# A change to a kernel

A Trainium2 kernel in Tile. Each change is traced through the code before it is run; then its result is given, and at the end why.

## The inputs

From the reference program:

~~~python
D_MODEL = 1024
BATCH = 1
SEQ = 128
DEPTH = 4
DEC_BATCH = 1
DEC_SEQ = 256
PAST_LEN = 128
GRID_W = 64
N_MIXERS = 3
N_LRU_LAYERS = (DEPTH + 2) // 3
N_SC_LAYERS = (DEPTH + 1) // 3
N_POOL_LAYERS = DEPTH // 3
D_RNN = D_MODEL
N_LRU_BLOCKS = 16
LRU_BLOCK = D_RNN // N_LRU_BLOCKS
LRU_CONV_W = 4
LRU_PAD_L = 2
LRU_PAD_R = 1
LRU_C = 8.0
SC_CONV_W = 3
POOL_WINDOWS = (2, 4, 8, 16)
N_POOL_GROUPS = 4
POOL_GROUP = D_MODEL // N_POOL_GROUPS
D_FF = 4 * D_MODEL
ALPHA = (2.0 * DEPTH) ** 0.25
BETA = (8.0 * DEPTH) ** -0.25
LN_EPS = 1e-5
kernel_name = 'hybrid_rglru_shortconv_pool_diffusion_step'
_drawn_inputs = setup_inputs
def setup_inputs(seed: int = 0) -> dict:
    key = jax.random.key(seed)
    ks = jax.random.split(key, 32)
    f32 = jnp.float32
    def nrm(k, shape, s):
        return jax.random.normal(k, shape, f32) * s
    u = jax.random.uniform(ks[20], (N_LRU_LAYERS, 2, D_RNN), f32, minval=0.9, maxval=0.999)
    sig = u ** (1.0 / LRU_C)
    lam = jnp.log(sig) - jnp.log1p(-sig)
    return {
        'x_prompt': nrm(ks[0], (BATCH, SEQ, D_MODEL), 1.0),
        'x_sample': nrm(ks[1], (DEC_BATCH, DEC_SEQ, D_MODEL), 1.0),
        'state_lru': nrm(ks[2], (DEC_BATCH, N_LRU_LAYERS, 2, D_RNN), 0.5),
        'c': nrm(ks[3], (DEC_BATCH, D_MODEL), 1.0),
        'c_ctx': nrm(ks[4], (D_MODEL,), 1.0),
        'w_mod': nrm(ks[5], (DEPTH, D_MODEL, 6 * D_MODEL), D_MODEL ** -0.5),
        'b_mod': nrm(ks[6], (DEPTH, 6 * D_MODEL), 0.02),
        'ln_g': 1.0 + nrm(ks[7], (DEPTH, 2, D_MODEL), 0.02),
        'ln_b': nrm(ks[8], (DEPTH, 2, D_MODEL), 0.02),
        'mlp_w1': nrm(ks[9], (DEPTH, D_MODEL, D_FF), D_MODEL ** -0.5),
        'mlp_b1': nrm(ks[10], (DEPTH, D_FF), 0.02),
        'mlp_w2': nrm(ks[11], (DEPTH, D_FF, D_MODEL), BETA * D_FF ** -0.5),
        'mlp_b2': nrm(ks[12], (DEPTH, D_MODEL), 0.02),
        'lru_w_in': nrm(ks[13], (N_LRU_LAYERS, D_MODEL, 2 * D_RNN), D_MODEL ** -0.5),
        'lru_conv_w': nrm(ks[14], (N_LRU_LAYERS, LRU_CONV_W, D_RNN), LRU_CONV_W ** -0.5),
        'lru_conv_b': nrm(ks[15], (N_LRU_LAYERS, D_RNN), 0.02),
        'lru_w_a': nrm(ks[16], (N_LRU_LAYERS, 2, N_LRU_BLOCKS, LRU_BLOCK, LRU_BLOCK), LRU_BLOCK ** -0.5),
        'lru_b_a': nrm(ks[17], (N_LRU_LAYERS, 2, D_RNN), 0.02),
        'lru_w_x': nrm(ks[18], (N_LRU_LAYERS, 2, N_LRU_BLOCKS, LRU_BLOCK, LRU_BLOCK), LRU_BLOCK ** -0.5),
        'lru_b_x': nrm(ks[19], (N_LRU_LAYERS, 2, D_RNN), 0.02),
        'lru_lambda': lam,
        'lru_w_out': nrm(ks[21], (N_LRU_LAYERS, D_RNN, D_MODEL), BETA * D_RNN ** -0.5),
        'sc_w_in': nrm(ks[22], (N_SC_LAYERS, D_MODEL, 3 * D_MODEL), D_MODEL ** -0.5),
        'sc_conv_w': nrm(ks[23], (N_SC_LAYERS, SC_CONV_W, D_MODEL), SC_CONV_W ** -0.5),
        'sc_w_out': nrm(ks[24], (N_SC_LAYERS, D_MODEL, D_MODEL), BETA * D_MODEL ** -0.5),
        'pool_w': nrm(ks[25], (N_POOL_LAYERS, N_POOL_GROUPS, POOL_GROUP, POOL_GROUP), BETA * POOL_GROUP ** -0.5),
        'pool_scale': 1.0 + nrm(ks[26], (N_POOL_LAYERS, D_MODEL), 0.1),
    }
def setup_inputs(seed=0):
    import zlib
    import numpy as np
    out = dict(_drawn_inputs(seed))
    spreads = {}
    factors = {'mlp_b1': 4.834, 'mlp_b2': 3.475, 'lru_b_a': 8.0, 'lru_b_x': 8.0, 'pool_scale': 3.84}
    for name, (base, spread) in spreads.items():
        noise = np.random.default_rng([zlib.crc32(name.encode()), seed]).standard_normal(out[name].shape)
        drawn = base * np.exp(spread * noise) if base else spread * noise
        out[name] = __import__('jax').numpy.asarray(drawn.astype(out[name].dtype))
    for name, factor in factors.items():
        out[name] = (out[name] * factor).astype(out[name].dtype)
    return out
~~~

## The kernel

This version passes the check below. Parts that the changes do not touch are left out, as marked.

~~~python
import heapq
import math
from contextlib import ExitStack
import numpy as np
import concourse.bass as bass
import concourse.tile as tile
from concourse import mybir
from concourse._compat import with_exitstack
F32 = mybir.dt.float32
F32R = mybir.dt.float32r
I32 = mybir.dt.int32
AF = mybir.ActivationFunctionType
ALU = mybir.AluOpType
P = 128
D = 1024
C = D // P
DEPTH = 4
TP = 128
TS = 256
T = TP + TS
DFF = 4 * D
ALPHA = (2.0 * DEPTH) ** 0.25
LN_EPS = 1e-5
GRID_W = 64
WINDOWS = (2, 4, 8, 16)
CONDS = ((0, TP), (TP, T))
LG = 388
LB = 392
LRU_SEG = ((0, TP, 0), (TP + 3, TP + 3 + TS, TP))
SCB = T + 3
PG = T + 8
PBUF = T + 24
BLK = 16
def ktouter(ms, kts):
    return [(k, m) for k in kts for m in ms]
def mouter(ms, kts):
    return [(k, m) for m in ms for k in kts]
# ... lines 38 to 41 left out
ORD_LIN = ktouter([8, 9, 0, 1], K8) + mouter([10, 11, 2, 3, 12, 13, 4, 5, 14, 15, 6, 7], K8)
ORD_LOUT = (
# ... lines 44 to 51 left out
SC_M = [m for c in range(8) for m in (8 + c, 16 + c, c)]
ORD_SCIN = ktouter(SC_M[:4], K8) + mouter(SC_M[4:], K8)
ORD_OUT = mouter(range(8), K8)
ORD_POOL = [(2 * g + k, 2 * g + m) for g in range(4) for m in range(2) for k in range(2)]
PCOLS = {}
_n = 0
for _name, _w in (
# ... lines 59 to 70 left out
    ("lam", 2 * C * 2),
    ("edge", 2 * C * 2 * 3),
    ("h0b", 2 * C),
    ("scw", C * 3),
    ("psc", C * 2),
):
    PCOLS[_name] = (_n, _n + _w)
    _n += _w
NPAR = _n
NEARLY = PCOLS["pos"][1]
RAW_BUFS = 4
W_BUFS = 4
@with_exitstack
def backbone_kernel(ctx, tc, xT, inv, par, wmod0, wmod, w1, w2, lin, lgate, lout, scin, scout, poolw, y_out, st_out):
    nc = tc.nc
    act, vec, gp, pe = nc.scalar, nc.vector, nc.gpsimd, nc.tensor
    const = ctx.enter_context(tc.tile_pool(name="const", bufs=1))
    rawp = ctx.enter_context(tc.tile_pool(name="rawp", bufs=RAW_BUFS))
    wp = ctx.enter_context(tc.tile_pool(name="wp", bufs=W_BUFS))
    hidp = ctx.enter_context(tc.tile_pool(name="hidp", bufs=16))
    hp = ctx.enter_context(tc.tile_pool(name="hp", bufs=8))
    tmpp = ctx.enter_context(tc.tile_pool(name="tmpp", bufs=9))
    psp = ctx.enter_context(tc.tile_pool(name="psp", bufs=7, space=bass.MemoryType.PSUM))
    psg = ctx.enter_context(tc.tile_pool(name="psg", bufs=1, space=bass.MemoryType.PSUM))
    uid = [0]
    def nm(s):
        uid[0] += 1
        return f"{s}_{uid[0]}"
    def acc():
        return psp.tile([P, 512], F32, tag="acc", name=nm("acc"))
    def tmp(n=T):
        return tmpp.tile([P, LB], F32, tag="tmp", name=nm("tmp"))[:, :n]
    def cst(n, name, dt=F32):
        return const.tile([P, n], dt, tag=name, name=name)
    items = []
    def X(fn):
        items.append(("x", fn))
    def G(ap, fn):
        items.append(("g", ap, fn))
    def W(ap, tiles):
        raw = ["raw", ap, (len(tiles) + 7) // 8]
        for i in range(0, len(tiles), 8):
            items.append(("w", raw, i // 8, tiles[i : i + 8]))
    def SPLIT(*ks):
        items.append(("s", ks))
    tickno = [0]
    heap = []
    seq = [0]
    def defer(n, fn):
        seq[0] += 1
        heapq.heappush(heap, (tickno[0] + n, seq[0], fn))
    def tick():
        tickno[0] += 1
        while heap and heap[0][0] <= tickno[0]:
            heapq.heappop(heap)[2]()
    def flush():
        while heap:
            heapq.heappop(heap)[2]()
    def mm3(ps, hi, lo, xs, first, last, lazy=None):
        xhi, xlo = xs
        pe.matmul(ps, lhsT=hi, rhs=xhi, start=first, stop=False)
        pe.matmul(ps, lhsT=lo, rhs=xhi, start=False, stop=False)
        late = lambda: pe.matmul(ps, lhsT=hi, rhs=xlo, start=False, stop=last)
        if lazy is None:
            late()
        else:
            lazy.append(late)
    def linear(blocks, order, rhs, n, done, kt, wide=0):
        open_ = {}
        lazy, fin = [], []
        def make(i, k, m):
            def f(hi, lo):
                if m not in open_:
                    open_[m] = [acc(), 0]
                ps, cnt = open_[m]
                mm3(ps[:, :n], hi, lo, rhs(k), cnt == 0, cnt == kt - 1, lazy if i < wide else None)
                open_[m][1] += 1
                if cnt == kt - 1:
                    del open_[m]
                    fin.append((m, ps))
                if i >= wide or i % 4 == 3:
                    for g in lazy:
                        g()
                    lazy.clear()
                    for a in fin:
                        done(*a)
                    fin.clear()
            return f
        for i in range(0, len(order), BLK):
            W(blocks[i // BLK], [make(i + t, k, m) for t, (k, m) in enumerate(order[i : i + BLK])])
    def split_hi_lo(src, hi, lo, on_lo=None):
        act.activation(hi, src, AF.Copy)
        (on_lo or vec).tensor_tensor(lo, src, hi.bitcast(F32), op=ALU.subtract)
    par_e = cst(NEARLY, "par_e")
    par_t = cst(NPAR, "par")
    def pv(name):
        a, b = PCOLS[name]
        return par_t[:, a:b]
    ones_s = cst(P, "ones_s")
    ones_m = cst(P, "ones_m")
    sil = const.tile([P, C, 32], F32, tag="sil", name="sil")
    sth = cst(C * 2, "sth")
    ag = cst(DEPTH * 2 * C * 2, "ag")
    ab = cst(DEPTH * 2 * C * 2, "ab")
# ... lines 175 to 181 left out
    ssb = cst(T, "ssb")
    lruA, lruB = cst(2 * LB, "lruA"), cst(2 * LB, "lruB")
    Xt = [cst(T, f"X{c}") for c in range(C)]
    modT = {}
    comb = {}
    def lnv(t, l, j):
        o = (l * 2 + j) * C * 2
        return t[:, o : o + C * 2]
    def col(t, c, k):
        i = 2 * c + k
        return t[:, i : i + 1]
    def lru_col(t, j, c, d):
        i = (j * C + c) * 2 + d
        return t[:, i : i + 1]
# ... lines 196 to 200 left out
        vec.tensor_scalar(sth, sth, 1.0, 0.5, op0=ALU.add, op1=ALU.mult)
# ... lines 202 to 220 left out
        vec.tensor_tensor(y, y, lam, op=ALU.max)
        vec.tensor_scalar(y, y, 85.0, -1.0, op0=ALU.min, op1=ALU.mult)
        vec.tensor_scalar(n, y, 1.4426950408889634, mag, op0=ALU.mult, op1=ALU.add)
# ... lines 224 to 229 left out
        vec.tensor_scalar(e.bitcast(I32), n.bitcast(I32), 23, None, op0=ALU.logical_shift_left)
        stt(e, q, 1.0, e, op0=ALU.add, op1=ALU.mult)
        vec.tensor_scalar(q, e, 2.0, None, op0=ALU.add)
        vec.reciprocal(q, q)
        vec.tensor_tensor(r, e, q, op=ALU.mult)
        vec.tensor_tensor(s2, r, r, op=ALU.mult)
# ... lines 236 to 242 left out
        vec.tensor_scalar(c8q, y, 2.0, None, op0=ALU.mult)
    gps = [None]
    def gemv(l, u):
        def chunk(k):
            def f(raw):
                if k == 0:
                    gps[0] = psg.tile([P, 512], F32, tag="g", name=nm("g"))
                for j in range(4):
                    pe.matmul(
                        gps[0][32 * j : 32 * j + 32, :],
                        lhsT=sil[:, k, :],
                        rhs=raw[:, 512 * j : 512 * j + 512],
                        start=(k == 0),
                        stop=(k == C - 1),
                        tile_position=(0, 32 * j),
                    )
                if k == C - 1:
                    finish(l, u)
            return f
        return [(wmod[l, u, k], chunk(k)) for k in range(C)]
    def finish(l, u):
        m = const.tile([P, 32], F32, tag=f"m{l % 2}{u}", name=f"m{l}{u}")
# ... lines 265 to 276 left out
        def ct(s):
            return const.tile([P, n2], F32, tag=f"{s}{l % 2}", name=f"{s}{l}")
# ... lines 279 to 307 left out
    first_mod = const.tile([P, 32], F32, tag="m00", name="m00")
    first_ps = [None]
    def gemv_first(h):
        def chunk(k):
            def f(raw):
                if k == 0:
                    first_ps[0] = acc()
                for i in range(2):
                    for j in range(4):
                        pe.matmul(
                            first_ps[0][32 * j : 32 * j + 32, :256],
                            lhsT=sil[:, 2 * k + i, :],
                            rhs=raw[:, 1024 * i + 256 * j : 1024 * i + 256 * j + 256],
                            start=(k == 0 and i == 0),
                            stop=(k == 3 and i == 1),
                            tile_position=(0, 32 * j),
                        )
                if k == 3:
                    t = tmp(256)
                    vec.transpose(t, first_ps[0][:, :256])
                    sel = lambda x: x.rearrange("p (s c k) -> p s c k", s=2, k=2)[:, :, 4 * h : 4 * h + 4, :]
                    o = PCOLS["bmod0"][0]
                    vec.tensor_tensor(
                        sel(first_mod),
                        t.rearrange("p (s c k) -> p s c k", s=2, k=32)[:, :, :, 0:2],
                        sel(par_e[:, o : o + 32]),
                        op=ALU.add,
                    )
                    one = first_mod[:, 16 + 8 * h : 24 + 8 * h]
                    vec.tensor_scalar(one, one, 1.0, None, op0=ALU.add)
            return f
        return [(wmod0[h, k], chunk(k)) for k in range(4)]
    gq = []
    for l in range(DEPTH):
        for u in range(3):
            if l or u:
                gq.extend(gemv(l, u))
    gpos = [0]
    def GV(n):
        for _ in range(n):
            if gpos[0] < len(gq):
                G(*gq[gpos[0]])
                gpos[0] += 1
    def spread(start, n):
        n = min(n, len(gq) - gpos[0])
        body = items[start:]
        del items[start:]
        at = [(i + 1) * len(body) // (n + 1) for i in range(n)]
        for i, it in enumerate(body):
            while at and at[0] <= i:
                at.pop(0)
                GV(1)
            items.append(it)
        GV(len(at))
    hcur = {}
    def resid(c, ps, g, segs=((0, TP, 0), (TP, T, TP))):
        for k, (a, b, o) in enumerate(segs):
            n = b - a
            vec.scalar_tensor_tensor(
                Xt[c][:, o : o + n], ps[:, a:b], col(g, c, k), Xt[c][:, o : o + n], op0=ALU.mult, op1=ALU.add
            )
    def ln_evac(idx, segs=((0, TP, 0), (TP, T, TP)), s2eng=None):
        sq = {}
        held = []
        s2eng = s2eng or gp
        def done(c, ps):
            resid(c, ps, comb["g", idx], segs)
            if c == 0:
                def shift():
                    pss = acc()
                    pe.matmul(pss[:, :T], lhsT=ones_s, rhs=Xt[0], start=True, stop=True)
                    act.activation(ssb, pss[:, :T], AF.Copy)
                    for i in range(C):
                        gp.tensor_tensor(Xt[i], Xt[i], ssb, op=ALU.subtract)
                    sq[0] = tmp()
                    act.activation(sq[0], Xt[0], AF.Square)
                    for i in held:
                        stat(i)
                    held.clear()
                defer(3, shift)
            elif 0 in sq:
                stat(c)
            else:
                held.append(c)
        def stat(c):
            sq[c] = tmp()
            act.activation(sq[c], Xt[c], AF.Square)
            if c == 1:
                gp.tensor_tensor(s1t, Xt[0], Xt[1], op=ALU.add)
                s2eng.tensor_tensor(s2t, sq[0], sq[1], op=ALU.add)
            elif c < 7:
                gp.tensor_tensor(s1t, s1t, Xt[c], op=ALU.add)
                s2eng.tensor_tensor(s2t, s2t, sq[c], op=ALU.add)
            else:
                hcur["sq7"] = sq[7]
        return done
    def ln_tail(idx, dst, n_pre=2, n_post=4):
        GV(n_pre)
        def stats():
            m1, m2 = acc(), acc()
            hcur["m"] = (m1, m2)
            pe.matmul(m1[:, :T], lhsT=ones_m, rhs=s1t, start=True, stop=False)
            pe.matmul(m2[:, :T], lhsT=ones_m, rhs=s2t, start=True, stop=False)
            pe.matmul(m1[:, :T], lhsT=ones_m, rhs=Xt[7], start=False, stop=True)
            pe.matmul(m2[:, :T], lhsT=ones_m, rhs=hcur["sq7"], start=False, stop=True)
        X(stats)
        GV(n_post)
        def tail():
            m1, m2 = (t[:, :T] for t in hcur["m"])
            msq, v, y0, w, r = tmp(), tmp(), tmp(), tmp(), tmp()
            def cen(c):
                vec.tensor_tensor(Xt[c], Xt[c], m1, op=ALU.subtract)
            act.activation(msq, m1, AF.Square)
            cen(0)
            vec.scalar_tensor_tensor(v, m2, LN_EPS, msq, op0=ALU.add, op1=ALU.subtract)
            act.activation(y0, v, AF.Abs_reciprocal_sqrt)
            cen(1)
            vec.tensor_tensor(w, v, y0, op=ALU.mult)
            vec.scalar_tensor_tensor(w, w, -0.5, y0, op0=ALU.mult, op1=ALU.mult)
            vec.scalar_tensor_tensor(r, w, 1.5, y0, op0=ALU.add, op1=ALU.mult)
            fin = None
            for c in range(C):
                vec.tensor_tensor(Xt[c], Xt[c], r, op=ALU.mult)
                nxt = dst(c)
                if 1 < c + 2 < C:
                    cen(c + 2)
                if fin:
                    fin()
                fin = nxt
            fin()
        X(tail)
    def mod_h(c, src, gg, bb, out, offs=((0, TP), (TP, T)), on_vec=False):
        for k, (a, b) in enumerate(CONDS):
            o = offs[k][0]
            if on_vec:
                vec.tensor_scalar(
                    out[:, o : o + b - a], src[:, a:b], col(gg, c, k), col(bb, c, k), op0=ALU.mult, op1=ALU.add
                )
            else:
                act.activation(
                    out[:, o : o + b - a], src[:, a:b], AF.Identity, bias=col(bb, c, k), scale=col(gg, c, k)
                )
    def new_h(c, h):
        t = hp.tile([P, 2 * T], F32R, tag="h", name=nm("h"))
        hcur[c] = (t[:, :T], t[:, T:])
        act.activation(t[:, :T], h, AF.Copy)
        return lambda: vec.tensor_tensor(t[:, T:], h, t[:, :T].bitcast(F32), op=ALU.subtract)
    def to_h(idx, kind):
        def dst(c):
            gg, bb = comb["h", idx]
            if kind == "pool":
                mod_h(c, Xt[c], gg, bb, pool_buf[c], offs=((8, 0), (16 + TP, 0)))
                fin = pool_stage(c)
            else:
                h = tmp()
                mod_h(c, Xt[c], gg, bb, h, on_vec=(c == 0))
                fin = new_h(c, h)
            l, j = divmod(idx - 1, 2)
            g = lnv(ag, l, j)
            if j == 0:
                xb = comb["xb", idx]
                for k, (a, b) in enumerate(CONDS):
                    gp.tensor_scalar(
                        Xt[c][:, a:b], Xt[c][:, a:b], col(g, c, k), col(xb, c, k), op0=ALU.mult, op1=ALU.add
                    )
            else:
                xb = lnv(ab, l, j)
                gp.tensor_scalar(Xt[c], Xt[c], col(g, c, 0), col(xb, c, 0), op0=ALU.mult, op1=ALU.add)
            return fin
        return dst
    def final_y(c):
        g, b = lnv(pv("lng"), DEPTH - 1, 1), lnv(pv("lnb"), DEPTH - 1, 1)
        act.activation(Xt[c], Xt[c], AF.Identity, bias=col(b, c, 0), scale=col(g, c, 0))
        nc.sync.dma_start(y_out[c], Xt[c])
        return lambda: None
    hrhs = lambda k: hcur[k]
    hid = {}
    def hslot(m, n=T):
        t = hidp.tile([P, 2 * LB], F32R, tag="hid", name=nm("hid"))
        hid[m] = (t[:, :n], t[:, n : 2 * n])
        return hid[m]
    def hraw():
        return hidp.tile([P, 2 * LB], F32, tag="hid", name=nm("hidf"))
    hidrhs = lambda k: hid[k % 16]
    def mlp(l, ng=0):
        start = len(items)
        def up(m, ps):
            i = PCOLS["b1"][0] + l * 32 + m
            r, q = tmp(), tmp()
            hi, lo = hslot(m % 16)
            act.activation(r, ps[:, :T], AF.Relu, bias=par_t[:, i : i + 1])
            act.activation(hi, r, AF.Square)
            vec.tensor_tensor(q, r, r, op=ALU.mult)
            vec.tensor_tensor(lo, q, hi.bitcast(F32), op=ALU.subtract)
        def down0(m, ps):
            resid(m, ps, comb["g", 2 * l + 1])
        linear([w1[l, i] for i in range(8)], ORD_W1A, hrhs, T, up, 8, wide=32)
        linear([w2[l, i] for i in range(8)], ORD_W2[0], hidrhs, T, down0, 16)
        linear([w1[l, 8 + i] for i in range(8)], ORD_W1B, hrhs, T, up, 8)
        linear([w2[l, 8 + i] for i in range(8)], ORD_W2[1], hidrhs, T, ln_evac(2 * l + 1), 16)
        spread(start, ng)
    def lru(l, j, ng):
        S = {}
        ring = [0]
        def alloc():
            S["y"] = [hslot(c) for c in range(C)]
            S["ring"] = [hraw() for _ in range(8)] + [lruA, lruB]
            S["rec"] = [const.tile([P, LB], F32, tag=f"rec{i}", name=nm("rec")) for i in range(2)]
            for t in S["rec"]:
                gp.memset(t[:, 0:2], 0.0)
                gp.memset(t[:, 130:133], 0.0)
                gp.memset(t[:, 389:391], 0.0)
        def buf():
            ring[0] += 1
            return S["ring"][ring[0] % len(S["ring"])][:, : 2 * LG]
        def rec_done(c, ps):
# ... lines 524 to 526 left out
            xc = const.tile([P, LG], F32, tag=f"xc{c % 4}", name=nm("xc"))
# ... lines 528 to 538 left out
            t = const.tile([P, 2 * LG], F32R, tag=f"xs{c % 3}", name=nm("xs"))
# ... lines 540 to 547 left out
        def gates(g):
            def make(i):
                c, d, k = 2 * g + i // 4, (i // 2) % 2, i % 2
                def f(hi, lo):
                    if i % 4 == 0:
                        S["tr", c], S["ti", c] = buf(), buf()
                    ps = acc()[:, :LG]
                    mm3(ps, hi, lo, S["xs", c], True, True)
                    dst = S[("tr", "ti")[k], c][:, d * LG : (d + 1) * LG]
                    act.activation(dst, ps, AF.Tanh, scale=0.5, bias=lru_col((bah, bxh)[k], j, c, d))
                    if i == 7:
                        chain(g)
                return f
            W(lgate[j, g], [make(i) for i in range(8)])
# ... lines 562 to 581 left out
            def s_sqrt(c):
                act.activation(S["tau", c], S["tau", c], AF.Sqrt, scale=0.25)
                gp.tensor_tensor(S["ti", c], S["ti", c], S["tau", c], op=ALU.mult)
# ... lines 585 to 612 left out
            def s_y(c):
                gg = S["gg", c]
                vec.scalar_tensor_tensor(gg, gg, 0.5, S["hs", c], op0=ALU.mult, op1=ALU.mult)
                hi, lo = S["y"][c]
                split_hi_lo(gg, hi, lo)
# ... lines 618 to 629 left out
        def gate_done(c, ps):
            ps = ps[:, :T]
            q, t = tmp(), tmp()
            gg = const.tile([P, T], F32, tag=f"gg{c % 4}", name=nm("gg"))
# ... lines 634 to 636 left out
            def poly():
                vec.tensor_scalar(q, q, k0 * 0.044715, k0, op0=ALU.mult, op1=ALU.add)
                vec.tensor_tensor(q, q, ps, op=ALU.mult)
# ... lines 640 to 642 left out
        def in_done(m, ps):
            (rec_done if m >= 8 else gate_done)(m % 8, ps)
        def cut(n):
            out = part[: n]
            del part[:n]
            items.extend(out)
        X(alloc)
        start = len(items)
        linear([lin[j, i] for i in range(8)], ORD_LIN, hrhs, T, in_done, 8, wide=32)
        part = items[start:]
        del items[start:]
        cut(5)
        gates(0)
# ... lines 656 to 660 left out
        gates(3)
        spread(start + 4, ng)
        linear([lout[j, i] for i in range(4)], ORD_LOUT, lambda k: S["y"][k], T, ln_evac(2 * l, s2eng=vec), 8)
    def short_conv(l, ng=0):
        start = len(items)
        S = {}
        def alloc():
            S["y"] = [hslot(c) for c in range(C)]
            S["buf"] = [hraw() for _ in range(2)]
            S["cv"] = [hraw() for _ in range(2)]
            for t in S["buf"]:
                gp.memset(t[:, 0:1], 0.0)
                gp.memset(t[:, 129:130], 0.0)
                gp.memset(t[:, 386:387], 0.0)
        X(alloc)
        def done(m, ps):
            kind, c = divmod(m, 8)
            ps = ps[:, :T]
            buf, cv = S["buf"][c % 2], S["cv"][c % 2]
            if kind == 1:
                t = tmp()
                S["c", c] = t
                act.activation(t, ps, AF.Copy)
            elif kind == 2:
                t = S["c", c]
                for a, b, o in ((0, TP, 1), (TP, T, 2)):
                    vec.tensor_tensor(buf[:, a + o : b + o], t[:, a:b], ps[:, a:b], op=ALU.mult)
                w = PCOLS["scw"][0] + c * 3
                n = T + 1
                vec.tensor_scalar(cv[:, :n], buf[:, 0:n], par_t[:, w : w + 1], None, op0=ALU.mult)
                for k in range(1, 3):
                    vec.scalar_tensor_tensor(
                        cv[:, :n], buf[:, k : k + n], par_t[:, w + k : w + k + 1], cv[:, :n], op0=ALU.mult, op1=ALU.add
                    )
            else:
                t = tmp()
                for a, b, o in ((0, TP, 0), (TP, T, 1)):
                    vec.tensor_tensor(t[:, a:b], cv[:, a + o : b + o], ps[:, a:b], op=ALU.mult)
                hi, lo = S["y"][c]
                split_hi_lo(t, hi, lo)
        linear([scin[i] for i in range(12)], ORD_SCIN, hrhs, T, done, 8, wide=32)
        linear([scout[i] for i in range(4)], ORD_OUT, lambda k: S["y"][k], T, ln_evac(2 * l), 8)
        spread(start, ng)
    pool_buf = {}
    pinv = {}
    pool_w = []
    wi = [0]
    def pool_alloc():
        t = hraw()
        pinv["a"] = t
        t2 = hraw()
        pinv["b"] = t2
        pool_w[:] = [hraw() for _ in range(2)]
        nc.sync.dma_start(t, inv[:, : 2 * LB])
        nc.sync.dma_start(t2, inv[:, 2 * LB :])
        for c in range(C):
            b = hraw()
            pool_buf[c] = b[:, :PBUF]
            gp.memset(b[:, 0:8], 0.0)
            gp.memset(b[:, 8 + TP : 16 + TP], 0.0)
            gp.memset(b[:, PBUF - 8 : PBUF], 0.0)
    def pool_stage(c):
        g = c // 2
        win = WINDOWS[g]
        b = pool_buf[c]
        t = b
        n = PBUF
        w = 1
        while w < win:
            n -= w
            t2 = pool_w[wi[0] % 2]
            wi[0] += 1
            vec.tensor_tensor(t2[:, :n], t[:, :n], t[:, w : w + n], op=ALU.add)
            t = t2
            w *= 2
        o = 8 - win // 2
        iv = pinv["ab"[g // 2]][:, (g % 2) * LB : (g % 2 + 1) * LB]
        dd = tmp(PG)
        vec.tensor_tensor(dd, t[:, o : o + PG], iv, op=ALU.mult)
        vec.tensor_tensor(dd, dd, b[:, 8 : 8 + PG], op=ALU.subtract)
        hh = hp.tile([P, 2 * LB], F32R, tag="h", name=nm("h"))
        hcur[c] = (hh[:, :PG], hh[:, LB : LB + PG])
        act.activation(hh[:, :PG], dd, AF.Copy)
        return lambda: vec.tensor_tensor(
            hh[:, LB : LB + PG], dd, hh[:, :PG].bitcast(F32), op=ALU.subtract
        )
    def pool_mix(l):
        linear(
            [poolw],
            ORD_POOL,
            hrhs,
            PG,
            ln_evac(2 * l, segs=((0, TP, 0), (TP + 8, PG, TP)), s2eng=vec),
            2,
        )
    def first(h):
        p0 = PCOLS["pos"][0]
        view = lambda c: Xt[c][:, TP:].rearrange("p (r w) -> p r w", w=GRID_W)
        shp = [P, TS // GRID_W, GRID_W]
        fin = None
        for c in range(4 * h, 4 * h + 4):
            if h == 0:
                e = par_e[:, p0 + 4 * c : p0 + 4 * c + 4].unsqueeze(2)
            else:
                o = p0 + 16 + GRID_W * (c - 4)
                e = par_e[:, o : o + GRID_W].unsqueeze(1)
            vec.tensor_tensor(view(c), view(c), e.to_broadcast(shp), op=ALU.add)
        for c in range(4 * h, 4 * h + 4):
            t = tmp()
            mod_h(c, Xt[c], first_mod[:, 16:], first_mod[:, :16], t, on_vec=(c % 4 == 0))
            f = new_h(c, t)
            if fin:
                fin()
            fin = f
            gp.tensor_scalar(Xt[c], Xt[c], ALPHA, None, op0=ALU.mult)
        fin()
    def loads(*cs):
        for c in cs:
            nc.sync.dma_start(Xt[c], xT[c])
    for h in range(2):
# ... lines 781 to 785 left out
        else:
            G(*g[0])
            X(lambda: loads(*range(4, 8)))
            X(lambda: nc.sync.dma_start(par_t, par))
        for q in g[1:]:
            G(*q)
        X(lambda h=h: first(h))
        SPLIT(*((0, 1), (2, 3, 4))[h])
        if h == 0:
            head = len(items)
    X(setup_late)
    tail0 = len(items)
    lru(0, 0, 16)
    move = [it for it in items[tail0:] if it[0] != "x"][:2]
    for it in move:
        items.remove(it)
    items[head:head] = move
    ln_tail(1, to_h(1, "mm"))
    mlp(0, 2)
    ln_tail(2, to_h(2, "mm"))
    short_conv(1, 10)
    ln_tail(3, to_h(3, "mm"))
    mlp(1, 12)
    X(pool_alloc)
    ln_tail(4, to_h(4, "pool"))
    pool_mix(2)
    ln_tail(5, to_h(5, "mm"))
    mlp(2, 2)
    ln_tail(6, to_h(6, "mm"))
    lru(3, 1, 10)
    ln_tail(7, to_h(7, "mm"))
    mlp(3)
    ln_tail(8, final_y)
    X(lambda: nc.sync.dma_start(st_out, st))
    LEAD = W_BUFS - 1
    halves = [it for it in items if it[0] == "w"]
    index = {id(it): k for k, it in enumerate(halves)}
    auto = 2
    order = []
    def want(k):
        if k < len(halves) and halves[k][2] == 0:
            order.append(halves[k][1])
    for it in items:
        if it[0] == "g":
            order.append(it)
# ... lines 831 to 835 left out
    raws = {}
    dptr = [0]
    def issue():
        if dptr[0] < len(order):
            it = order[dptr[0]]
            dptr[0] += 1
            t = rawp.tile([P, BLK * P], F32, tag="raw", name=nm("raw"))
            ap = it[1]
            nc.sync.dma_start(t[:, : ap.shape[-1]], ap)
            raws[id(it)] = t
    wt = {}
    split_done = set()
    def split_a(k):
        _, raw, i, _ = halves[k]
        hi = wp.tile([P, 1024], F32R, tag="whi", name=nm("whi"))
        lo = wp.tile([P, 1024], F32R, tag="wlo", name=nm("wlo"))
        wt[k] = (hi, lo)
        act.activation(hi, raws[id(raw)][:, i * 1024 : (i + 1) * 1024], AF.Copy)
    def split_b(k):
        _, raw, i, _ = halves[k]
        hi, lo = wt[k]
        vec.tensor_tensor(lo, raws[id(raw)][:, i * 1024 : (i + 1) * 1024], hi.bitcast(F32), op=ALU.subtract)
        split_done.add(k)
        if i + 1 == raw[2]:
            del raws[id(raw)]
            issue()
    if True:
        started = False
        for it in items:
            if it[0] == "x":
                it[1]()
                if not started:
                    for _ in range(RAW_BUFS):
                        issue()
                    started = True
            elif it[0] == "g":
                it[2](raws.pop(id(it)))
                issue()
                tick()
            elif it[0] == "s":
                for k in it[1]:
                    split_a(k)
                    split_b(k)
            else:
                k = index[id(it)]
                if k not in split_done:
                    raise RuntimeError("split order")
                if k >= auto and k + LEAD < len(halves):
                    defer(2, lambda kk=k + LEAD: split_a(kk))
                    defer(4, lambda kk=k + LEAD: split_b(kk))
                hi, lo = wt[k]
                for i, f in enumerate(it[3]):
                    s = slice(i * P, (i + 1) * P)
                    f(hi[:, s], lo[:, s])
                    tick()
        flush()
def _pack(w, order):
    k, m = w.shape
    t = w.reshape(k // P, P, m // P, P)
    kk = np.array([o[0] for o in order])
    mm = np.array([o[1] for o in order])
    a = t[kk, :, mm, :].reshape(len(order) // BLK, BLK, P, P)
    return np.ascontiguousarray(a.transpose(0, 2, 1, 3).reshape(len(order) // BLK, P, BLK * P))
def _fm(a):
    a = np.asarray(a)
    return np.moveaxis(a.reshape(a.shape[:-1] + (a.shape[-1] // P, P)), -1, 0)
def _dup(a):
    return np.repeat(a[..., None], 2, axis=-1)
def _flat(a):
    return np.ascontiguousarray(a).reshape(P, -1)
def _pos_embed():
    nf = D // 4
    freq = np.exp(np.float32(-math.log(10000.0)) * np.arange(nf, dtype=np.float32) / np.float32(nf))
    out = []
    for n in (TS // GRID_W, GRID_W):
        ang = np.arange(n).astype(np.float32)[:, None] * freq
        e = np.concatenate([np.sin(ang), np.cos(ang)], axis=-1).astype(np.float32)
        out.append(_fm(e).transpose(0, 2, 1).reshape(P, -1))
    return np.concatenate(out, axis=1)
def _inv_counts():
    out = np.zeros((4, LB), np.float32)
    for g, w in enumerate(WINDOWS):
        for n, o in ((TP, 0), (TS, TP + 8)):
            t = np.arange(n)
            cnt = np.clip(t + w - w // 2, 0, n) - np.clip(t - w // 2, 0, n)
            out[g, o : o + n] = np.float32(1.0) / cnt.astype(np.float32)
    return np.ascontiguousarray(np.broadcast_to(out.reshape(1, -1), (P, 4 * LB)))
def _layout(i):
    a = {k: np.asarray(v) for k, v in i.items()}
    f = np.float32
    r = {}
    x = np.concatenate([a["x_prompt"][0], a["x_sample"][0]], axis=0)
    r["xT"] = np.ascontiguousarray(x.T).reshape(C, P, T)
    r["inv"] = _inv_counts()
    par = np.zeros((P, NPAR), f)
    def put(name, v):
        s, e = PCOLS[name]
        par[:, s:e] = _flat(v)
    put("cond", np.stack([_fm(a["c_ctx"]), _fm(a["c"][0])], axis=-1))
    put("bmod", _dup(_fm(a["b_mod"])))
    put("bmod0", _dup(_fm(a["b_mod"][0, : 2 * D])))
    put("pos", _pos_embed())
    put("lng", _dup(_fm(a["ln_g"])))
    put("lnb", _dup(_fm(a["ln_b"])))
    put("b1", _fm(a["mlp_b1"]))
    put("b2", _dup(_fm(a["mlp_b2"])))
    put("cw", _fm(a["lru_conv_w"]).transpose(0, 1, 3, 2))
    put("cb", _fm(a["lru_conv_b"]))
    put("ba", _fm(a["lru_b_a"]).transpose(0, 1, 3, 2))
    put("bx", _fm(a["lru_b_x"]).transpose(0, 1, 3, 2))
    put("lam", _fm(a["lru_lambda"]).transpose(0, 1, 3, 2))
    s0 = _fm(a["state_lru"][0])
    edge = np.zeros((P, 2, C, 2, 3), f)
    edge[:, :, :, 0, 2] = s0[:, :, 0, :]
    put("edge", edge)
    put("h0b", s0[:, :, 1, :])
    put("scw", _fm(a["sc_conv_w"][0]).transpose(0, 2, 1))
    put("psc", _dup(_fm(a["pool_scale"][0])))
    r["par"] = par
    wm = a["w_mod"].reshape(DEPTH, C, P, 3, 2, C, 4, 32).transpose(0, 3, 1, 2, 6, 4, 5, 7)
    r["wmod"] = np.ascontiguousarray(wm).reshape(DEPTH, 3, C, P, 2048)
    w0 = wm[0, 0].reshape(4, 2, P, 4, 2, 2, 4, 32).transpose(5, 0, 2, 1, 3, 4, 6, 7)
    r["wmod0"] = np.ascontiguousarray(w0).reshape(2, 4, P, 2048)
    r["w1"] = np.stack([_pack(w, ORD_W1A + ORD_W1B) for w in a["mlp_w1"]])
    r["w2"] = np.stack([_pack(w, ORD_W2[0] + ORD_W2[1]) for w in a["mlp_w2"]])
    r["lin"] = np.stack([_pack(w, ORD_LIN) for w in a["lru_w_in"]])
    lg = np.zeros((2, 4, P, 2, 2, 2, P), f)
    for q, name in enumerate(("lru_w_a", "lru_w_x")):
        w = a[name].reshape(2, 2, 4, 2, 2, 64, 64)
        for b in range(2):
            lg[:, :, b * 64 : b * 64 + 64, :, :, q, b * 64 : b * 64 + 64] = w[:, :, :, :, b].transpose(0, 2, 4, 3, 1, 5)
    r["lgate"] = lg.reshape(2, 4, P, 1024)
    r["lout"] = np.stack([_pack(w, ORD_LOUT) for w in a["lru_w_out"]])
    r["scin"] = _pack(a["sc_w_in"][0], ORD_SCIN)
    r["scout"] = _pack(a["sc_w_out"][0], ORD_OUT)
    pw = np.zeros((D, D), f)
    for g in range(4):
        pw[g * 256 : g * 256 + 256, g * 256 : g * 256 + 256] = a["pool_w"][0, g]
    r["poolw"] = _pack(pw, ORD_POOL)[0]
    return r
_INS = ["xT", "inv", "par", "wmod0", "wmod", "w1", "w2", "lin", "lgate", "lout", "scin", "scout", "poolw"]
def _build(arrays):
    import concourse.bacc as _bacc
    nc = _bacc.Bacc("TRN2", target_bir_lowering=False, num_devices=1, dynamic_dma_scratch_size=1024)
    args = [
        nc.dram_tensor(f"in_{n}", arrays[f"in_{n}"].shape, F32, kind="ExternalInput").ap() for n in _INS
    ]
    args.append(nc.dram_tensor("out_y", (C, P, T), F32, kind="ExternalOutput").ap())
    args.append(nc.dram_tensor("out_st", (P, 32), F32, kind="ExternalOutput").ap())
    with tile.TileContext(nc) as tc:
        backbone_kernel(tc, *args)
    return nc
def kernel(**inputs):
# ... lines 989 to 1001 left out
~~~

## The check

Each version is built for the chip and then run in the instruction-level simulator with its race detector on. The run must end, and the outputs must be finite and agree with the reference within bounds. A version can fail by a data race, a semaphore race, a deadlock, NaN or inf, wrong values, a read of memory that it has not written, or a refusal by the build. The simulator fills memory that was never written with NaN and refuses most reads of bytes that still belong to an earlier tile. Tile gives a tile its slot at its first write; tiles of one tag take their slots in the order in which the code first writes them, while other ready work may be reordered; a deadlock over slots is found when the kernel is built. The race detector takes semaphore waits and drains, with what follows from them, as order. Queue order serves between TensorE's matmuls and transposes, except in the row-tile case below; on another engine it does not order a compute instruction's write after an earlier compute instruction's read, whatever the distance. It also counts as data races, when nothing orders them, two engines on one PSUM bank and 32-partition quadrant, reads included; two matmuls from different row tiles of one tiling mode into one bank and quadrant; and two Pool instructions in which different Q7 cores both read or both write the same 16 partitions, the cores being counted from each operand's start partition. A wait on an engine's compute instruction covers its earlier compute instructions. Most reads of SBUF or PSUM bytes last written under another tensor's name are refused, padding included.

## Change 1, to the kernel above

~~~diff
--- before.py
+++ after.py
@@ -73,6 +73,7 @@
     ("h0b", 2 * C),
     ("scw", C * 3),
     ("psc", C * 2),
+    ("pedge", 64),
 ):
     PCOLS[_name] = (_n, _n + _w)
     _n += _w
@@ -81,14 +82,14 @@
 RAW_BUFS = 4
 W_BUFS = 4
 @with_exitstack
-def backbone_kernel(ctx, tc, xT, inv, par, wmod0, wmod, w1, w2, lin, lgate, lout, scin, scout, poolw, y_out, st_out):
+def backbone_kernel(ctx, tc, xT, par, wmod0, wmod, w1, w2, lin, lgate, lout, scin, scout, poolw, y_out, st_out):
     nc = tc.nc
     act, vec, gp, pe = nc.scalar, nc.vector, nc.gpsimd, nc.tensor
     const = ctx.enter_context(tc.tile_pool(name="const", bufs=1))
     rawp = ctx.enter_context(tc.tile_pool(name="rawp", bufs=RAW_BUFS))
     wp = ctx.enter_context(tc.tile_pool(name="wp", bufs=W_BUFS))
     hidp = ctx.enter_context(tc.tile_pool(name="hidp", bufs=16))
-    hp = ctx.enter_context(tc.tile_pool(name="hp", bufs=8))
+    hp = ctx.enter_context(tc.tile_pool(name="hp", bufs=1))
     tmpp = ctx.enter_context(tc.tile_pool(name="tmpp", bufs=9))
     psp = ctx.enter_context(tc.tile_pool(name="psp", bufs=7, space=bass.MemoryType.PSUM))
     psg = ctx.enter_context(tc.tile_pool(name="psg", bufs=1, space=bass.MemoryType.PSUM))
@@ -135,11 +136,13 @@
             late()
         else:
             lazy.append(late)
-    def linear(blocks, order, rhs, n, done, kt, wide=0):
+    def linear(blocks, order, rhs, n, done, kt, wide=0, before=None):
         open_ = {}
         lazy, fin = [], []
         def make(i, k, m):
             def f(hi, lo):
+                if before:
+                    before(i)
                 if m not in open_:
                     open_[m] = [acc(), 0]
                 ps, cnt = open_[m]
@@ -348,6 +351,10 @@
             if gpos[0] < len(gq):
                 G(*gq[gpos[0]])
                 gpos[0] += 1
+    def parking(back):
+        fetch, use = park()
+        items.insert(len(items) - back, ("x", fetch))
+        return use
     def spread(start, n):
         n = min(n, len(gq) - gpos[0])
         body = items[start:]
@@ -366,7 +373,7 @@
             vec.scalar_tensor_tensor(
                 Xt[c][:, o : o + n], ps[:, a:b], col(g, c, k), Xt[c][:, o : o + n], op0=ALU.mult, op1=ALU.add
             )
-    def ln_evac(idx, segs=((0, TP, 0), (TP, T, TP)), s2eng=None):
+    def ln_evac(idx, segs=((0, TP, 0), (TP, T, TP)), s2eng=None, late=False):
         sq = {}
         held = []
         s2eng = s2eng or gp
@@ -377,7 +384,7 @@
                     pss = acc()
                     pe.matmul(pss[:, :T], lhsT=ones_s, rhs=Xt[0], start=True, stop=True)
                     act.activation(ssb, pss[:, :T], AF.Copy)
-                    for i in range(C):
+                    for i in range(1 if late else C):
                         gp.tensor_tensor(Xt[i], Xt[i], ssb, op=ALU.subtract)
                     sq[0] = tmp()
                     act.activation(sq[0], Xt[0], AF.Square)
@@ -390,6 +397,8 @@
             else:
                 held.append(c)
         def stat(c):
+            if late:
+                (vec if c == 7 else gp).tensor_tensor(Xt[c], Xt[c], ssb, op=ALU.subtract)
             sq[c] = tmp()
             act.activation(sq[c], Xt[c], AF.Square)
             if c == 1:
@@ -401,8 +410,7 @@
             else:
                 hcur["sq7"] = sq[7]
         return done
-    def ln_tail(idx, dst, n_pre=2, n_post=4):
-        GV(n_pre)
+    def ln_tail(idx, dst, parked=None, ng=4, lazy=False):
         def stats():
             m1, m2 = acc(), acc()
             hcur["m"] = (m1, m2)
@@ -411,30 +419,38 @@
             pe.matmul(m1[:, :T], lhsT=ones_m, rhs=Xt[7], start=False, stop=True)
             pe.matmul(m2[:, :T], lhsT=ones_m, rhs=hcur["sq7"], start=False, stop=True)
         X(stats)
-        GV(n_post)
+        if parked:
+            X(parked)
+        GV(ng)
         def tail():
             m1, m2 = (t[:, :T] for t in hcur["m"])
             msq, v, y0, w, r = tmp(), tmp(), tmp(), tmp(), tmp()
             def cen(c):
                 vec.tensor_tensor(Xt[c], Xt[c], m1, op=ALU.subtract)
             act.activation(msq, m1, AF.Square)
-            cen(0)
             vec.scalar_tensor_tensor(v, m2, LN_EPS, msq, op0=ALU.add, op1=ALU.subtract)
             act.activation(y0, v, AF.Abs_reciprocal_sqrt)
+            cen(0)
             cen(1)
             vec.tensor_tensor(w, v, y0, op=ALU.mult)
             vec.scalar_tensor_tensor(w, w, -0.5, y0, op0=ALU.mult, op1=ALU.mult)
             vec.scalar_tensor_tensor(r, w, 1.5, y0, op0=ALU.add, op1=ALU.mult)
-            fin = None
-            for c in range(C):
+            hold = [None]
+            def chunk(c):
                 vec.tensor_tensor(Xt[c], Xt[c], r, op=ALU.mult)
                 nxt = dst(c)
                 if 1 < c + 2 < C:
                     cen(c + 2)
-                if fin:
-                    fin()
-                fin = nxt
-            fin()
+                if hold[0]:
+                    hold[0]()
+                hold[0] = nxt
+                if c == C - 1 or (lazy and c % 2 == 1):
+                    nxt()
+                    hold[0] = None
+            hcur["chunk"] = chunk
+            if not lazy:
+                for c in range(C):
+                    chunk(c)
         X(tail)
     def mod_h(c, src, gg, bb, out, offs=((0, TP), (TP, T)), on_vec=False):
         for k, (a, b) in enumerate(CONDS):
@@ -447,11 +463,33 @@
                 act.activation(
                     out[:, o : o + b - a], src[:, a:b], AF.Identity, bias=col(bb, c, k), scale=col(gg, c, k)
                 )
-    def new_h(c, h):
-        t = hp.tile([P, 2 * T], F32R, tag="h", name=nm("h"))
-        hcur[c] = (t[:, :T], t[:, T:])
-        act.activation(t[:, :T], h, AF.Copy)
-        return lambda: vec.tensor_tensor(t[:, T:], h, t[:, :T].bitcast(F32), op=ALU.subtract)
+    def h_pair(c, n):
+        if c == 0:
+            hcur["t"] = hp.tile([P, C * 2 * LB], F32R, tag="h", name=nm("h"))
+        t = hcur["t"][:, c * 2 * LB : (c + 1) * 2 * LB]
+        hcur[c] = (t[:, :n], t[:, LB : LB + n])
+        return hcur[c]
+    def new_h(c, h, n=T, lo_eng=None):
+        hi, lo = h_pair(c, n)
+        act.activation(hi, h, AF.Copy)
+        return lambda: (lo_eng or vec).tensor_tensor(lo, h, hi.bitcast(F32), op=ALU.subtract)
+    def park(n=3):
+        todo = gq[gpos[0] : gpos[0] + n]
+        gpos[0] += len(todo)
+        def fetch():
+            if not todo:
+                return
+            t = hp.tile([P, C * 2 * LB], F32, tag="h", name=nm("park"))
+            for i, q in enumerate(todo):
+                v = t[:, i * BLK * P : (i + 1) * BLK * P]
+                nc.sync.dma_start(v, q[0])
+                parked.append((q[1], v))
+        def use():
+            for f, v in parked:
+                f(v)
+            parked.clear()
+        parked = []
+        return fetch, use
     def to_h(idx, kind):
         def dst(c):
             gg, bb = comb["h", idx]
@@ -506,6 +544,7 @@
         linear([w1[l, 8 + i] for i in range(8)], ORD_W1B, hrhs, T, up, 8)
         linear([w2[l, 8 + i] for i in range(8)], ORD_W2[1], hidrhs, T, ln_evac(2 * l + 1), 16)
         spread(start, ng)
+        return parking(12)
     def lru(l, j, ng):
         S = {}
         ring = [0]
@@ -661,6 +700,7 @@
         gates(3)
         spread(start + 4, ng)
         linear([lout[j, i] for i in range(4)], ORD_LOUT, lambda k: S["y"][k], T, ln_evac(2 * l, s2eng=vec), 8)
+        return parking(6)
     def short_conv(l, ng=0):
         start = len(items)
         S = {}
@@ -701,18 +741,16 @@
         linear([scin[i] for i in range(12)], ORD_SCIN, hrhs, T, done, 8, wide=32)
         linear([scout[i] for i in range(4)], ORD_OUT, lambda k: S["y"][k], T, ln_evac(2 * l), 8)
         spread(start, ng)
+        return parking(6)
     pool_buf = {}
-    pinv = {}
-    pool_w = []
-    wi = [0]
+    pool_t = {}
     def pool_alloc():
-        t = hraw()
-        pinv["a"] = t
-        t2 = hraw()
-        pinv["b"] = t2
-        pool_w[:] = [hraw() for _ in range(2)]
-        nc.sync.dma_start(t, inv[:, : 2 * LB])
-        nc.sync.dma_start(t2, inv[:, 2 * LB :])
+        pool_t["one"] = hraw()
+        pool_t["cs"] = [hraw() for _ in range(2)]
+        pool_t["s"] = [hraw() for _ in range(2)]
+        gp.memset(pool_t["one"][:, :PBUF], 1.0)
+        for t in pool_t["cs"]:
+            gp.memset(t[:, 0:1], 0.0)
         for c in range(C):
             b = hraw()
             pool_buf[c] = b[:, :PBUF]
@@ -723,36 +761,40 @@
         g = c // 2
         win = WINDOWS[g]
         b = pool_buf[c]
-        t = b
-        n = PBUF
-        w = 1
-        while w < win:
-            n -= w
-            t2 = pool_w[wi[0] % 2]
-            wi[0] += 1
-            vec.tensor_tensor(t2[:, :n], t[:, :n], t[:, w : w + n], op=ALU.add)
-            t = t2
-            w *= 2
+        s, cs = pool_t["s"][c % 2], pool_t["cs"][c % 2]
         o = 8 - win // 2
-        iv = pinv["ab"[g // 2]][:, (g % 2) * LB : (g % 2 + 1) * LB]
-        dd = tmp(PG)
-        vec.tensor_tensor(dd, t[:, o : o + PG], iv, op=ALU.mult)
-        vec.tensor_tensor(dd, dd, b[:, 8 : 8 + PG], op=ALU.subtract)
-        hh = hp.tile([P, 2 * LB], F32R, tag="h", name=nm("h"))
-        hcur[c] = (hh[:, :PG], hh[:, LB : LB + PG])
-        act.activation(hh[:, :PG], dd, AF.Copy)
-        return lambda: vec.tensor_tensor(
-            hh[:, LB : LB + PG], dd, hh[:, :PG].bitcast(F32), op=ALU.subtract
+        if win == 2:
+            vec.tensor_tensor(s[:, :PG], b[:, o : o + PG], b[:, o + 1 : o + 1 + PG], op=ALU.add)
+        elif win == 4:
+            n = PBUF - 1
+            vec.tensor_tensor(cs[:, 1 : 1 + n], b[:, :n], b[:, 1 : 1 + n], op=ALU.add)
+            vec.tensor_tensor(s[:, :PG], cs[:, 1 + o : 1 + o + PG], cs[:, 3 + o : 3 + o + PG], op=ALU.add)
+        else:
+            vec.tensor_tensor_scan(
+                cs[:, 1 : 1 + PBUF], pool_t["one"][:, :PBUF], b, 0.0, op0=ALU.mult, op1=ALU.add
+            )
+            vec.tensor_tensor(s[:, :PG], cs[:, o + win : o + win + PG], cs[:, o : o + PG], op=ALU.subtract)
+        e0 = PCOLS["pedge"][0] + 16 * g
+        edge = par_t[:, e0 : e0 + 16].rearrange("p (a b) -> p a b", b=8)
+        for at, step in ((0, TP - 8), (TP + 8, TS - 8)):
+            v = s[:, at : at + 2 * step].rearrange("p (a b) -> p a b", b=step)[:, :, 0:8]
+            vec.tensor_tensor(v, v, edge, op=ALU.mult)
+        vec.scalar_tensor_tensor(
+            s[:, :PG], s[:, :PG], 1.0 / win, b[:, 8 : 8 + PG], op0=ALU.mult, op1=ALU.subtract
         )
-    def pool_mix(l):
+        return new_h(c, s[:, :PG], PG, lo_eng=gp)
+    def pool_mix(l, ng):
+        start = len(items)
         linear(
             [poolw],
             ORD_POOL,
             hrhs,
             PG,
-            ln_evac(2 * l, segs=((0, TP, 0), (TP + 8, PG, TP)), s2eng=vec),
+            ln_evac(2 * l, segs=((0, TP, 0), (TP + 8, PG, TP)), s2eng=vec, late=True),
             2,
+            before=lambda i: [hcur["chunk"](2 * (i // 4) + q) for q in range(2)] if i % 4 == 0 else None,
         )
+        spread(start, ng)
     def first(h):
         p0 = PCOLS["pos"][0]
         view = lambda c: Xt[c][:, TP:].rearrange("p (r w) -> p r w", w=GRID_W)
@@ -795,27 +837,27 @@
             head = len(items)
     X(setup_late)
     tail0 = len(items)
-    lru(0, 0, 16)
+    use = lru(0, 0, 20)
     move = [it for it in items[tail0:] if it[0] != "x"][:2]
     for it in move:
         items.remove(it)
     items[head:head] = move
-    ln_tail(1, to_h(1, "mm"))
-    mlp(0, 2)
-    ln_tail(2, to_h(2, "mm"))
-    short_conv(1, 10)
-    ln_tail(3, to_h(3, "mm"))
-    mlp(1, 12)
+    ln_tail(1, to_h(1, "mm"), use)
+    use = mlp(0, 0)
+    ln_tail(2, to_h(2, "mm"), use)
+    use = short_conv(1, 6)
+    ln_tail(3, to_h(3, "mm"), use)
+    use = mlp(1, 5)
     X(pool_alloc)
-    ln_tail(4, to_h(4, "pool"))
-    pool_mix(2)
+    ln_tail(4, to_h(4, "pool"), use, lazy=True)
+    pool_mix(2, 5)
     ln_tail(5, to_h(5, "mm"))
-    mlp(2, 2)
-    ln_tail(6, to_h(6, "mm"))
-    lru(3, 1, 10)
-    ln_tail(7, to_h(7, "mm"))
-    mlp(3)
-    ln_tail(8, final_y)
+    use = mlp(2, 4)
+    ln_tail(6, to_h(6, "mm"), use)
+    use = lru(3, 1, 9)
+    ln_tail(7, to_h(7, "mm"), use)
+    use = mlp(3)
+    ln_tail(8, final_y, use)
     X(lambda: nc.sync.dma_start(st_out, st))
     LEAD = W_BUFS - 1
     halves = [it for it in items if it[0] == "w"]
@@ -859,36 +901,35 @@
         if i + 1 == raw[2]:
             del raws[id(raw)]
             issue()
-    if True:
-        started = False
-        for it in items:
-            if it[0] == "x":
-                it[1]()
-                if not started:
-                    for _ in range(RAW_BUFS):
-                        issue()
-                    started = True
-            elif it[0] == "g":
-                it[2](raws.pop(id(it)))
-                issue()
+    started = False
+    for it in items:
+        if it[0] == "x":
+            it[1]()
+            if not started:
+                for _ in range(RAW_BUFS):
+                    issue()
+                started = True
+        elif it[0] == "g":
+            it[2](raws.pop(id(it)))
+            issue()
+            tick()
+        elif it[0] == "s":
+            for k in it[1]:
+                split_a(k)
+                split_b(k)
+        else:
+            k = index[id(it)]
+            if k not in split_done:
+                raise RuntimeError("split order")
+            if k >= auto and k + LEAD < len(halves):
+                defer(2, lambda kk=k + LEAD: split_a(kk))
+                defer(4, lambda kk=k + LEAD: split_b(kk))
+            hi, lo = wt[k]
+            for i, f in enumerate(it[3]):
+                s = slice(i * P, (i + 1) * P)
+                f(hi[:, s], lo[:, s])
                 tick()
-            elif it[0] == "s":
-                for k in it[1]:
-                    split_a(k)
-                    split_b(k)
-            else:
-                k = index[id(it)]
-                if k not in split_done:
-                    raise RuntimeError("split order")
-                if k >= auto and k + LEAD < len(halves):
-                    defer(2, lambda kk=k + LEAD: split_a(kk))
-                    defer(4, lambda kk=k + LEAD: split_b(kk))
-                hi, lo = wt[k]
-                for i, f in enumerate(it[3]):
-                    s = slice(i * P, (i + 1) * P)
-                    f(hi[:, s], lo[:, s])
-                    tick()
-        flush()
+    flush()
 def _pack(w, order):
     k, m = w.shape
     t = w.reshape(k // P, P, m // P, P)
@@ -912,21 +953,20 @@
         e = np.concatenate([np.sin(ang), np.cos(ang)], axis=-1).astype(np.float32)
         out.append(_fm(e).transpose(0, 2, 1).reshape(P, -1))
     return np.concatenate(out, axis=1)
-def _inv_counts():
-    out = np.zeros((4, LB), np.float32)
+def _pool_edges():
+    out = np.ones((4, 2, 8), np.float32)
     for g, w in enumerate(WINDOWS):
-        for n, o in ((TP, 0), (TS, TP + 8)):
-            t = np.arange(n)
-            cnt = np.clip(t + w - w // 2, 0, n) - np.clip(t - w // 2, 0, n)
-            out[g, o : o + n] = np.float32(1.0) / cnt.astype(np.float32)
-    return np.ascontiguousarray(np.broadcast_to(out.reshape(1, -1), (P, 4 * LB)))
+        t = np.arange(TP)
+        cnt = np.clip(t + w - w // 2, 0, TP) - np.clip(t - w // 2, 0, TP)
+        f = np.float32(w) / cnt.astype(np.float32)
+        out[g, 0], out[g, 1] = f[:8], f[-8:]
+    return np.ascontiguousarray(np.broadcast_to(out.reshape(1, -1), (P, 64)))
 def _layout(i):
     a = {k: np.asarray(v) for k, v in i.items()}
     f = np.float32
     r = {}
     x = np.concatenate([a["x_prompt"][0], a["x_sample"][0]], axis=0)
     r["xT"] = np.ascontiguousarray(x.T).reshape(C, P, T)
-    r["inv"] = _inv_counts()
     par = np.zeros((P, NPAR), f)
     def put(name, v):
         s, e = PCOLS[name]
@@ -951,6 +991,7 @@
     put("h0b", s0[:, :, 1, :])
     put("scw", _fm(a["sc_conv_w"][0]).transpose(0, 2, 1))
     put("psc", _dup(_fm(a["pool_scale"][0])))
+    put("pedge", _pool_edges())
     r["par"] = par
     wm = a["w_mod"].reshape(DEPTH, C, P, 3, 2, C, 4, 32).transpose(0, 3, 1, 2, 6, 4, 5, 7)
     r["wmod"] = np.ascontiguousarray(wm).reshape(DEPTH, 3, C, P, 2048)
@@ -973,7 +1014,7 @@
         pw[g * 256 : g * 256 + 256, g * 256 : g * 256 + 256] = a["pool_w"][0, g]
     r["poolw"] = _pack(pw, ORD_POOL)[0]
     return r
-_INS = ["xT", "inv", "par", "wmod0", "wmod", "w1", "w2", "lin", "lgate", "lout", "scin", "scout", "poolw"]
+_INS = ["xT", "par", "wmod0", "wmod", "w1", "w2", "lin", "lgate", "lout", "scin", "scout", "poolw"]
 def _build(arrays):
     import concourse.bacc as _bacc
     nc = _bacc.Bacc("TRN2", target_bir_lowering=False, num_devices=1, dynamic_dma_scratch_size=1024)
~~~

### Trace

1. Hunks in order.
 - `PCOLS` gains `pedge`, 64 columns at the end of `par`; the `inv` argument goes.
 - `hp` drops from 8 bufs to 1.
 - `linear` gains `before(i)`.
 - `parking(back)` inserts a `fetch` item.
 - `ln_evac(late)` moves the `ssb` subtraction into `stat`.
 - `ln_tail` gains `parked`, `ng`, `lazy`; `cen(0)` moves; the chunk loop becomes `chunk(c)`.
 - `h_pair`/`new_h` put all eight hi/lo pairs in one tag-`h` tile; `park` puts up to three gemv weights in the same tag.
 - `mlp`, `lru`, `short_conv` return `parking(12)`, `(6)`, `(6)`.
 - The pool gets `one`, `cs`, `s` tiles, a scan and an edge multiply; `pool_mix` runs chunks through `before`.
 - The driver has new GV counts; the run loop is dedented; `_pool_edges` replaces `_inv_counts`.

2. Space. The old tag `h` held 8 slots of 2*LB = 784 floats, 25088 bytes. The new tile is `C * 2 * LB` = 6272 floats, also 25088 bytes, in one slot. Three parked chunks need 3*2048 = 6144 floats, which fit. `par` grows 256 bytes. The full total cannot be formed from the printed lines, and the growth is small.

3. One slot for `h` and `park`: does `fetch` come, in code order, before a last read of the live h tile? That would be a slot deadlock if that read depended on the `fetch` or on work behind it.
 - `mlp`: W1A, W2[0], W1B, W2[1] are 16 "w" items each. For `mlp(2, 4)`, spread places its G items before w indices 12, 25, 38, 51. An insert 12 from the end lands before w index 52, and the last `hrhs` reader is index 47. For `mlp(0, 0)` it is also 52. For `mlp(1, 5)` the positions are 10, 21, 32, 42, 53; 12 from the end leaves either eleven or twelve w items after it, still above 48.
 - `short_conv(1, 6)`: 24 scin plus 8 scout items, G before 4, 9, 13, 18, 22, 27. The insert is before w index 26, after scin ends at 23. Its `wide=32` lazies flush at `i % 4 == 3`, long before.
 - `lru`: lout has 8 items and the insert leaves 6 after it; lout reads `S["y"]`, not h. The cuts between are partly left out, but lin must be complete for lout to have its y.
 Every reader precedes the DMA that claims the slot.

4. The other direction: the park tile against the next h tile. `X(parked)` runs the matmuls after `stats`, and `tail` comes after that, so the first `act.activation(hi, h, AF.Copy)` for c = 0 follows all park reads. For pool, `hcur["t"]` is allocated inside `pool_mix`, later still; the h tile of `ln_tail(5)` follows all 16 pool matmuls. `first(1)` handles c = 4..7 and reuses `hcur["t"]` from c = 0. The fetch waits until the old tile is released; the matmuls being awaited use weights whose loads were issued earlier. No cycle arises.

5. Gemv order and deadlines. `gq` has 11*8 = 88 chunks. Running totals: lru(0) 20, park 23, GV 27; mlp(0) 27, park 30, GV 34; short_conv 40, 43, 47; mlp(1) 52, 55, 59; pool 64, GV 68; mlp(2) 72, 75, 79; lru(3) 88.
 If each u supplies its two of the six modulation vectors in order, the gates and shifts need: 8 before lout of layer 0 (20), 16 at tail 1 (27), 24 at tail 2 (34), 32 at scout (at least 34), 40 at tail 3 (47), 48 at tail 4 (59), 56 at pool_mix (59), 64 at tail 5 (68), 72 at tail 6 (79), 80 at lout of layer 3 (88), 88 at tail 7. All are met; `finish` is partly left out.
 `park()` advances `gpos` after the spread and before the tail's GV, while `use` runs between those groups, so the k order inside each accumulation holds. After 88, `todo` is empty and `fetch` returns.

6. Modulation tags `m{l % 2}{u}` have one slot. finish(2,0) happens at chunk 48, inside mlp(1), when layer 0 is done. finish(3,0) at 72 is in mlp(2), after layer 1's last gate in mlp(1) and tail 4. No live tile is overtaken in the printed uses.

7. Lazy chunks. `before` fires at i = 0, 4, 8, 12 and runs chunks 2g, 2g+1. `ORD_POOL` group g reads k = 2g, 2g+1, so both hi and lo exist: at odd c, `hold[0]()` closes c-1 and `nxt()` closes c. Chunks 0 and 1 rely on `cen(0)`, `cen(1)` in the tail; chunk 0 centres 2, chunk 5 centres 7.
 Does `m1` pin an accumulator bank? Order of banks: m1, m2, m=0, m=1, pss, m=2, m=3 fill seven; m=4 is opened at i = 8 after `before(8)` has run cen(7). m2 was read out in the tail, so a free bank exists even if m1's is the one claimed.

8. `r` stays in a `tmp` slot until chunk 7 at i = 12. Through it the pool opens sq tiles and the two of `finish`, as `dd` is gone. Nine slots with five from the tail: sq0..sq3 take the rest, sq4 takes a released one, and r dies before sq6 and sq7. It closes.

9. Is the late subtraction right? done(0) is at i = 1, defer(3) fires after i = 3, when done(1) has put 1 in `held`. Shift subtracts `ssb` from Xt[0] only, then `stat(1)` subtracts from Xt[1]. For c = 2..7, `0 in sq` sends `done` to `stat(c)`, which subtracts once, after chunk c and its residual. All eight get it exactly once, c = 7 on vec before the statistics matmul.

10. Pool bytes and bounds. `cs[:, 0:1]` is zeroed in both tiles; the scan writes 1..408 of 784, over b, whose pads 0-7, 136-143, 400-407 and data 8-135, 144-399 are all written. `one` is filled to 408. win 16: o = 0, reading up to 16+392 = 408. win 8: up to 404. win 4: pair sums in 1..407, reading up to 3+6+392 = 401. win 2: up to 400. The sums equal b[o+j .. o+j+win-1], the old window.
 The scan form `(one * state) + b` is a prefix sum. A running sum of a few hundred has rounding near 1e-5, divided by 8 or 16: small.

11. Edges. Prompt: at = 0, step = 120, columns 0-7 and 120-127. Sample: at = 136, step = 248, columns 136-143 and 384-391; the view ends at 632 < 784 and only written columns are selected. Factors `w / cnt` for 128 tokens serve 256 too, since the boundary is at most 8 wide. The gap 128-135 is finite and `segs` skips it. `pedge` arrives with `par_t`, whose DMA covers NPAR.

12. Operand legality. `lo_eng=gp` reads s and hi and writes lo, all SBUF; the Trainium skill's PSUM page bars Pool only from PSUM. The new Vector operands all start at partition 0, so the two-quadrant hang in the Vector engine page does not arise. The `hid` tag needs 13 pool tiles of 16 slots, claimed after mlp(1)'s reads. Reuse of `s` by c+2 is an ordinary tracked write after read.

13. Raw loads: `order` is rebuilt from the new item list and parked chunks are not in it; each consumed raw still issues one. Lines near `want` are partly left out, but the four-ahead rule is untouched. Dedenting the loop changes nothing.

14. Weighing: no failing line found. The riskiest new access is the parked DMA into the single `h` slot; it is closed by `items.insert(len(items) - back, ("x", fetch))` landing past the last `hrhs` reader, and by `X(parked)` before `X(tail)`. The remaining doubt lies in left-out lines (`finish`, setup) and total space. The forecast is that the version should pass.

Verdict before the run: it passes the check (chance of passing: 84 in 100).

### Result

The version passed the check.

## Why change 1 passed

A near version read memory that it had not written, or went out of bounds:

~~~text
RuntimeError: Attempt to read data for sbuf tensor h_1154_7927 (id: 1008) accessed memory that's potentially conflicting with
  - park_1085_7436 (line 481, id: 945)
~~~

From that version to this one:

~~~diff
--- before.py
+++ after.py
@@ -445,6 +445,7 @@
                     hold[0]()
                 hold[0] = nxt
-                if c == C - 1:
+                if c == C - 1 or (lazy and c % 2 == 1):
                     nxt()
+                    hold[0] = None
             hcur["chunk"] = chunk
             if not lazy:
~~~

The weak place is the low half of an odd chunk in the lazy pool path. `new_h` writes the high half at once but returns the `lo` subtraction as a closure, which `chunk` keeps in `hold[0]` until the next chunk. In `pool_mix`, `before(i)` runs only chunks 2g and 2g+1, and the four weight blocks of group g follow, reading both halves of `hcur[2g]` and `hcur[2g+1]`.

`if c == C - 1 or (lazy and c % 2 == 1): nxt()` writes the odd chunk's low half before those matmuls, and `hold[0] = None` keeps the next chunk from running that closure again.

The near version closed only c = 7 there. Chunk 1's low half would be written in chunk 2, at i = 4, after i = 1 and i = 3 had read it; chunks 3 and 5 were late in the same way. Tag `h` has one slot, shared with `park`, so those bytes still held parked weights. That fits the message: a read of `h_1154_7927` conflicting with `park_1085_7436`. It names no instruction; the reader is likely the late matmul with `rhs=xlo`.

The deciding order is in the code. The rule that refuses bytes of an earlier tile is the check's.

On a chip. No chip run of this version is shown, and a pass in the simulator leaves that open.

The trace in hindsight. Step 7 decided it: "at odd c, `hold[0]()` closes c-1 and `nxt()` closes c".

Step 3 is false at "G before 4, 9, 13, 18, 22, 27" and "before w index 26". `start` precedes `X(alloc)`, so the body has 33 items: the G items fall before w indices 3, 8, 13, 17, 22, 27, and the fetch before 27, still past 23.

Step 4's "all 16 pool matmuls" is 16 weight blocks, 48 matmuls through `mm3`.

Step 14 called the parked DMA the riskiest access; the near failure was the unwritten low half.

Steps 3, 5 and 13 rested partly on left-out lines, step 5's deadlines on a guess. The pass settles the doubt over space and `finish`.

To carry over. When a loop of deferred writes is split into groups that run just ahead of their readers, check that each group's last deferred write is issued before that group's first reader, most of all where the tile's slot last held another tile.
